# Gated short convolution and squared-ReLU MLP with RMS norms and residuals

A Trainium2 kernel in Tile, and a series of changes to it. Each change is traced through the code, then its result is given.

The kernel runs a gated short-convolution block and a squared-ReLU MLP, each with an RMS norm and a residual, over 512 tokens of width 2048. Apart from the first two, weight blocks of 2048 by 256 are multiplied either by `plain` in four steps or by `fast` in seven, a seven-product scheme on quarters, and the fp32 operands of the weight products are split into `hi` and `lo` parts for the tensor engine. Under `tc.manual_schedule()`, iteration i issues in code order the products of step i, the evacuation (`out`) of step i − 1, the additions of step i + 3, the operand split of step i + 2, and then the calls registered with `at(i, ...)`. In the pool `mw` the tags `c` and `xt` have two slots each and `q` has three, while activations travel between phases through DRAM tiles. The framework derives every wait from the order in which the code accesses the tiles.

## The inputs

The reference program's inputs, by name, type and shape:

~~~text
x: float32 [1, 512, 2048]
norm_mix: float32 [1, 2048]
norm_mlp: float32 [1, 2048]
mlp_w1: float32 [1, 2048, 8192]
mlp_w2: float32 [1, 8192, 2048]
conv_w_in: float32 [1, 2048, 6144]
conv_w: float32 [1, 3, 2048]
conv_w_out: float32 [1, 2048, 2048]
pool_w_in: float32 [0, 2048, 2048]
pool_w_group: float32 [0, 4, 512, 512]
pool_scale: float32 [0, 2048]
att_w_qkv: float32 [0, 2048, 6144]
att_q_norm: float32 [0, 128]
att_k_norm: float32 [0, 128]
att_rel_bias: float32 [0, 16, 513]
att_w_out: float32 [0, 2048, 2048]
ssm_a_re: float32 [0, 128, 64]
ssm_a_im: float32 [0, 128, 64]
ssm_log_dt: float32 [0, 128]
ssm_b_re: float32 [0, 128, 64, 16]
ssm_b_im: float32 [0, 128, 64, 16]
ssm_c_re: float32 [0, 128, 16, 64]
ssm_c_im: float32 [0, 128, 16, 64]
ssm_d: float32 [0, 2048]
ssm_w_glu: float32 [0, 2048, 4096]
~~~

## The kernel

This version passes the check below.

~~~python
from contextlib import ExitStack
import concourse.bass as bass
import concourse.tile as tile
from concourse import mybir
from concourse.masks import make_identity
from concourse._compat import with_exitstack
F32 = mybir.dt.float32
F32R = mybir.dt.float32r
AF = mybir.ActivationFunctionType
ALU = mybir.AluOpType
P = 128
D = 2048
S = 512
DFF = 8192
KT = D // P
NP = KT // 2
HS = S // 2
GC = 256
XC = 512
NG = D // GC
NCH = DFF // D
QK = 4
WARM = 22
RING = 3
LEAD = 2
RMS_EPS = 1e-6
Y11, T1, T2, Y22, T3, Y21, T4, Y12 = range(8)
PLACE = {Y11: 0, Y12: 1, Y21: 2, Y22: 3, T1: 4, T2: 5, T3: 6, T4: 7}
HOME = {Y11: 0, Y12: 1, T1: 1, Y21: 2, Y22: 3}
X11, S1, S2, S4, S3, X12, X22 = range(7)
@with_exitstack
def trunk_kernel(
    ctx: ExitStack,
    tc: tile.TileContext,
    x: bass.AP,
    norm_mix: bass.AP,
    norm_mlp: bass.AP,
    mlp_w1: bass.AP,
    mlp_w2: bass.AP,
    conv_w_in: bass.AP,
    conv_w: bass.AP,
    conv_w_out: bass.AP,
    out: bass.AP,
):
    nc = tc.nc
    x, out = x[0], out[0]
    w_in, w_out = conv_w_in[0], conv_w_out[0]
    w1, w2 = mlp_w1[0], mlp_w2[0]
    act, dve, pe = nc.scalar, nc.vector, nc.tensor
    dram = ctx.enter_context(tc.tile_pool(name="dram", bufs=1, space=bass.MemoryType.DRAM))
    cst = ctx.enter_context(tc.tile_pool(name="cst", bufs=1))
    wp = ctx.enter_context(tc.tile_pool(name="wp", bufs=2))
    psum = ctx.enter_context(tc.tile_pool(name="psum", bufs=8, space=bass.MemoryType.PSUM))
    x_res = dram.tile([NG, P, 2 * S], F32, name="x_res")
    x_mid = dram.tile([NG, P, 2 * S], F32, name="x_mid")
    gated = dram.tile([NP, P, 8, HS], F32, name="gated")
    normed = dram.tile([NP, P, 8, HS], F32, name="normed")
    hidden = [dram.tile([NP, P, 8, HS], F32, name=f"hidden{i}") for i in range(NCH)]
    ident = cst.tile([P, P], F32, name="ident")
    ones = cst.tile([P, P], F32, name="ones")
    par = cst.tile([P, P], F32, name="par")
    rbc = cst.tile([P, S], F32, name="rbc")
    ssq = cst.tile([P, S], F32, name="ssq")
    cst.tile([P, 80], F32, name="ahead")
    quart = [cst.tile([P, 4, NP, HS], F32R, name=f"q_{n}") for n in ("hi", "lo")]
    sums = [cst.tile([P, 2, NP, HS], F32R, name=f"t_{n}") for n in ("hi", "lo")]
    cst.tile([P, 16], F32, name="behind")
    last_sum = [cst.tile([P, NP, HS], F32R, name=f"u_{n}") for n in ("hi", "lo")]
    def form(i):
        if i == T4:
            return last_sum
        return [quart[n][:, HOME[i]] if i in HOME else sums[n][:, i == T3] for n in range(2)]
    def gain(which, kt):
        return par[:, which * KT + kt : which * KT + kt + 1]
    def tap(i, kt):
        return par[:, (2 + i) * KT + kt : (2 + i) * KT + kt + 1]
    def split(hi, lo, src):
        act.copy(hi, src)
        dve.tensor_tensor(out=lo, in0=src, in1=hi.bitcast(F32), op=ALU.subtract)
    def bank():
        return psum.tile([P, S], F32, tag="acc", name="acc")
    def token_factors(tile):
        total = bank()
        pe.matmul(total, ones, ssq, start=True, stop=True)
        m, t = tile("m"), tile("t")
        dve.tensor_scalar(m, total, 1.0 / D, RMS_EPS, op0=ALU.mult, op1=ALU.add)
        act.activation(t, m, AF.Sqrt)
        dve.reciprocal(rbc, t)
        dve.tensor_tensor(out=t, in0=rbc, in1=rbc, op=ALU.mult)
        dve.tensor_tensor(out=t, in0=t, in1=m, op=ALU.mult)
        dve.tensor_scalar(t, t, -0.5, 1.5, op0=ALU.mult, op1=ALU.add)
        dve.tensor_tensor(out=rbc, in0=rbc, in1=t, op=ALU.mult)
    def load(w, r0, c0):
        r = wp.tile([P, KT, GC], F32, tag="r", name="r")
        for k in range(0, KT, QK):
            src = w[r0 + k * P : r0 + (k + QK) * P, c0 : c0 + GC]
            nc.sync.dma_start(r[:, k : k + QK, :], src.rearrange("(k p) c -> p k c", p=P))
        return r
    def operand(src, shape):
        hi = wp.tile(shape, F32R, tag="whi", name="whi", bufs=RING)
        lo = wp.tile(shape, F32R, tag="wlo", name="wlo", bufs=RING)
        split(hi, lo, src)
        return hi, lo
    def plain_operand(r, k0):
        return operand(r[:, k0 : k0 + QK, :], [P, QK, GC])
    def plain_products(acc, w, k0, k_first):
        hi, lo = w
        js, ks = range(2), range(QK)
        for j, k in [(j, k) for k in ks for j in js] if k_first else [(j, k) for j in js for k in ks]:
            cs, kt = slice(j * P, (j + 1) * P), k0 + k
            a, b = (quart[i][:, kt % 2 * 2 : kt % 2 * 2 + 2, kt // 2, :] for i in range(2))
            pe.matmul(acc[j], hi[:, k, cs], a, start=kt == 0, stop=False)
            pe.matmul(acc[j], hi[:, k, cs], b, start=False, stop=False)
            pe.matmul(acc[j], lo[:, k, cs], a, start=False, stop=kt == KT - 1)
    def quarters(r):
        v = r.rearrange("p (k h) c -> p k h c", h=2)
        x11, x12, x21, x22 = v[:, :, 0, :P], v[:, :, 1, :P], v[:, :, 0, P:], v[:, :, 1, P:]
        shape = [P, NP, P]
        s_a = wp.tile(shape, F32, tag="s", name="s")
        s_b = wp.tile(shape, F32, tag="s", name="s")
        def tt(o, a, b, op=ALU.subtract):
            dve.tensor_tensor(out=o, in0=a, in1=b, op=op)
        add = {
            S1: lambda: tt(s_a, x21, x22, ALU.add),
            S2: lambda: tt(s_b, s_a, x11),
            S4: lambda: tt(s_a, x12, s_b),
            S3: lambda: tt(x21, x11, x21),
        }
        src = {X11: x11, S1: s_a, S2: s_b, S4: s_a, S3: x21, X12: x12, X22: x22}
        return add, {i: lambda t=t: operand(t, shape) for i, t in src.items()}
    def differences(q):
        def tt(o, a, b):
            dve.tensor_tensor(out=q[:, o, :], in0=q[:, a, :], in1=q[:, b, :], op=ALU.subtract)
        tt(slice(4, 8, 2), slice(1, 4, 2), slice(0, 2))
        tt(5, 3, 4)
        tt(7, 2, 5)
    steps = []
    between = {}
    def at(i, fn, *args):
        between.setdefault(i, []).append((fn, args))
    loads = []
    def new_block(w, r0, c0, n):
        box = {"start": len(steps), "end": len(steps) + n}
        at(loads[-2]["end"] - LEAD - 1 if len(loads) > 1 else -1, lambda: box.update(r=load(w, r0, c0)))
        loads.append(box)
        return box
    def tile_c(box):
        box["c"] = mw.tile([P, 2, S], F32, tag="c", name="c")
        return box["c"]
    def plain(w, r0, c0):
        box = new_block(w, r0, c0, KT // QK)
        def multiply(op, k0):
            if k0 == 0:
                box["acc"] = [bank() for _ in range(2)]
            plain_products(box["acc"], op, k0, k_first=True)
        def out(k0):
            if k0 == KT - QK:
                c = tile_c(box)
                for j in range(2):
                    act.copy(c[:, j, :], box["acc"][j])
        for k0 in range(0, KT, QK):
            steps.append((
                lambda: None,
                lambda k0=k0: plain_operand(box["r"], k0),
                lambda op, k0=k0: multiply(op, k0),
                lambda k0=k0: out(k0),
            ))
        return box
    def fast(w, r0, c0, late=False):
        box = new_block(w, r0, c0, 7)
        t0, t1 = slice(0, HS), slice(HS, S)
        def add(i):
            if "made" not in box:
                box["made"] = quarters(box["r"])
            if late and i in (S1, S2):
                if i == S2:
                    box["made"][0][S1]()
                    box["made"][0][S2]()
            else:
                box["made"][0].get(i, lambda: None)()
        def multiply(op, i):
            if i == X11:
                bx, by, bz = (bank()[:, :HS] for _ in range(3))
                box["acc"] = {X11: bx, S1: bz, S2: bx, S4: bz, S3: bx, X12: by, X22: bx}
            acc = box["acc"][i]
            hi, lo = op
            f_hi, f_lo = form(i)
            for k in range(NP):
                first, last = k == 0 and i in (X11, S1, X12), k == NP - 1
                pe.matmul(acc, hi[:, k, :], f_hi[:, k, :], start=first, stop=False, skip_group_check=True)
                pe.matmul(acc, hi[:, k, :], f_lo[:, k, :], start=False, stop=False, skip_group_check=True)
                pe.matmul(acc, lo[:, k, :], f_hi[:, k, :], start=False, stop=last, skip_group_check=True)
        def out(i):
            acc = box["acc"][i]
            c = tile_c(box) if i == X11 else box["c"]
            o = {
                X11: c[:, 0, t0], S1: c[:, 1, t1], S2: c[:, 0, t1], S4: c[:, 0, t1],
                S3: c[:, 1, t1], X12: c[:, 0, t0], X22: c[:, 1, t0],
            }[i]
            if i in (S4, S3, X12):
                dve.tensor_tensor(out=o, in0=acc, in1=o, op=ALU.add)
            else:
                act.copy(o, acc)
        for i in (X11, X12, S2, S1, S3, S4, X22) if late else range(7):
            steps.append((
                lambda i=i: add(i),
                lambda i=i: box["made"][1][i](),
                lambda op, i=i: multiply(op, i),
                lambda i=i: out(i),
            ))
        return box
    def tile_q(name):
        return mw.tile([P, 8, HS], F32, tag="q", name=name, bufs=3)
    def tile_x(name="xt"):
        return mw.tile([P, 2, 16 + S], F32, tag="xt", name=name)
    def fetch(box, src, i):
        box[i] = tile_q("f")
        nc.sync.dma_start(box[i], src[:, :, PLACE[i], :].rearrange("k p t -> p k t"))
    def settle(box, i):
        split(*form(i), box.pop(i))
    def fetch_pairs(box, src, k, n):
        box[k] = tile_q("f")
        for i in range(n):
            nc.sync.dma_start(box[k][:, 4 * i : 4 * i + 4, :], src[k + i, :, :4, :])
    def settle_pairs(box, k, n):
        f = box.pop(k).rearrange("p (k q) t -> p q k t", q=4)[:, :, :n, :]
        split(*(quart[i][:, :, k : k + n, :] for i in range(2)), f)
    def settle_last(box):
        split(*(quart[i][:, :, NP - 1, :] for i in range(2)), box["q"][:, :4, :])
    def pass_over(last, first, src):
        s, f, box = last["start"], first["start"], {}
        at(s - 2, fetch_pairs, box, src, 0, 2)
        at(s, fetch_pairs, box, src, 2, 2)
        at(s + 1, settle_pairs, box, 0, 2)
        at(s + 1, fetch_pairs, box, src, 4, 2)
        at(s + 2, settle_pairs, box, 2, 2)
        at(s + 3, settle_pairs, box, 4, 2)
        at(s + 3, fetch_pairs, box, src, 6, 1)
        at(f, settle_pairs, box, 6, 1)
        at(f, settle_last, last)
        box = {}
        at(f + 1, fetch, box, src, T2)
        at(f + 2, fetch, box, src, T3)
        at(f + 3, settle, box, T2)
        at(f + 3, fetch, box, src, T1)
        at(f + 3, settle, box, T3)
        at(f + 3, fetch, box, src, T4)
        at(f + 4, settle, box, T1)
        at(f + 6, settle, box, T4)
    def exchange(start, src, reads):
        box = {}
        for i in range(7):
            at(start + reads[i], fetch, box, src, i)
        for i, t in enumerate((2, 3, 4, 6, 9, 10, 11)):
            at(start + t, settle, box, i)
    wide = lambda t: t.unsqueeze(1).to_broadcast([P, 2, S])
    flat = lambda t: t.rearrange("p i t -> p (i t)")
    def tt(o, a, b, op):
        dve.tensor_tensor(out=o, in0=a, in1=b, op=op)
    def keep(box, dst):
        nc.sync.dma_start(dst, box["q"])
    def conv(n, box_c, box_v, d):
        e = box_v["end"]
        def product():
            tt(box_v["c"], box_c["c"], box_v["c"], ALU.mult)
        def factor():
            u = box_v["u"] = tile_x("u")
            dve.memset(u[:, :, 14:16], 0.0)
            tt(u[:, :, 16:], box_v["c"], wide(ssq), ALU.mult)
        def taps():
            u = box_v["u"]
            cv = box_v["cv"] = tile_x("cv")[:, :, :S]
            for j in range(2):
                act.activation(cv[:, j, :], u[:, j, 14 : 14 + S], AF.Copy, scale=tap(0, 2 * n + j))
                for i in (1, 2):
                    dve.scalar_tensor_tensor(
                        out=cv[:, j, :], in0=u[:, j, 14 + i : 14 + i + S], scalar=tap(i, 2 * n + j),
                        in1=cv[:, j, :], op0=ALU.mult, op1=ALU.add,
                    )
        at(e, product)
        at(e + d, factor)
        at(e + d + 1, taps)
    def gate(n, box_v, box, d):
        def product():
            q = box["q"] = tile_q("q")
            tt(box["c"], box["c"], box_v["cv"], ALU.mult)
            tt(q[:, :4, :].rearrange("p (i h) t -> p i (h t)", h=2), box["c"], wide(rbc), ALU.mult)
        at(box["end"] + d, product)
        at(box["end"] + d, lambda: differences(box["q"]))
        at(box["end"] + d + 1, keep, box, gated[n])
    def residual(n, box, d):
        def fetch_x():
            box["x"] = tile_x()[:, :, :S]
            nc.sync.dma_start(box["x"], x_res[n].rearrange("p (i t) -> p i t", i=2))
        def product():
            q, xt = tile_q("q"), box["x"]
            box["q"] = q
            tt(xt, box["c"], xt, ALU.add)
            for j in range(2):
                act.activation(
                    q[:, 2 * j : 2 * j + 2, :].rearrange("p h t -> p (h t)"), xt[:, j, :], AF.Copy,
                    scale=gain(1, 2 * n + j),
                )
            differences(q)
        def rest():
            xt, c = box["x"], box["c"]
            nc.sync.dma_start(x_mid[n].rearrange("p (i t) -> p i t", i=2), xt)
            act.activation(c, xt, AF.Square)
            for j in range(2):
                if n + j == 0:
                    tt(ssq, c[:, 0, :], c[:, 1, :], ALU.add)
                elif n:
                    tt(ssq, ssq, c[:, j, :], ALU.add)
        at(box["start"] + 1, fetch_x)
        at(box["end"] + d, product)
        at(box["end"] + d + 1, keep, box, normed[n])
        at(box["end"] + d + 1, rest)
    def squared_relu(n, box):
        def product():
            c = box["c"]
            q = box["q"] = tile_q("q")
            dve.scalar_tensor_tensor(out=c, in0=c, scalar=0.0, in1=wide(rbc), op0=ALU.max, op1=ALU.mult)
            act.activation(q[:, :4, :].rearrange("p q t -> p (q t)"), flat(c), AF.Square)
        at(box["end"] + 2, product)
        at(box["end"] + 3, lambda: differences(box["q"]))
        at(box["end"] + 4, keep, box, hidden[n // NP][n % NP])
    def add_up(ch, n, box):
        def fetch_x():
            box["x"] = tile_x()[:, :, :S]
            nc.sync.dma_start(box["x"], x_mid[n].rearrange("p (i t) -> p i t", i=2))
        def product():
            tt(box["c"], box["c"], box["x"], ALU.add)
        def finish():
            c = box["c"]
            o = tile_q("o").rearrange("p a t -> p (a t)")[:, : S // P * GC]
            o = o.rearrange("p (b c) -> p b c", b=S // P)
            for b in range(0, S // P, 2):
                pt = bank()
                for i in range(2):
                    for j in range(2):
                        pe.transpose(
                            pt[:, i * GC + j * P : i * GC + (j + 1) * P],
                            c[:, j, (b + i) * P : (b + i + 1) * P], ident,
                        )
                act.copy(o[:, b : b + 2, :].rearrange("p b c -> p (b c)"), pt)
            nc.sync.dma_start(out[:, n * GC : (n + 1) * GC].rearrange("(b p) c -> p b c", p=P), o)
        if ch < NCH - 1:
            at(box["end"] + 1, lambda: nc.gpsimd.dma_start(x_mid[n], flat(box["c"]), accum_op=ALU.add))
        else:
            at(box["start"] + 2, fetch_x)
            at(box["end"] + 2, product)
            at(box["end"] + 4, finish)
    parts = [D, 2 * D, 0]
    with tc.tile_pool(name="xin", bufs=2) as xin:
        rows = xin.tile([5 * KT, P], F32, name="rows", bufs=1)
        dve.memset(ones, 1.0)
        dve.memset(rows, 0.0)
        make_identity(nc, ident)
        act.dma_start(rows[:KT], norm_mix[0].rearrange("(k p) -> k p", p=P))
        act.dma_start(rows[KT : 2 * KT], norm_mlp[0].rearrange("(k p) -> k p", p=P))
        act.dma_start(rows[2 * KT :], conv_w[0].rearrange("t (k p) -> (t k) p", p=P))
        warm = bank()
        for _ in range(WARM):
            pe.matmul(warm[:, :P], ones, ones, start=True, stop=True)
        pc = bank()
        pe.transpose(pc[:, : 5 * KT], rows, ident[: 5 * KT, : 5 * KT])
        dve.tensor_copy(par[:, : 5 * KT], pc[:, : 5 * KT])
        acc_n = [[bank() for _ in range(2)] for _ in range(2)]
        r_n = [wp.tile([P, KT, GC], F32, tag="r", name="r") for _ in range(2)]
        XK = XC // P
        for c in range(D // XC):
            xn = xin.tile([P, S // P, XC], F32, tag="xn", name="xn")
            for b in range(S // P):
                nc.sync.dma_start(
                    xn[:, b, :], x[b * P : (b + 1) * P, c * XC : (c + 1) * XC]
                )
            for i in range(2):
                src = w_in[c * XC : (c + 1) * XC, parts[i] : parts[i] + GC]
                nc.sync.dma_start(
                    r_n[i][:, c * XK : (c + 1) * XK, :], src.rearrange("(k p) c -> p k c", p=P)
                )
            for j in range(0, XK, 2):
                xs = xin.tile([P, 2, S], F32, tag="xs", name="xs")
                for i in range(2):
                    kt = c * XK + j + i
                    pt = bank()
                    for b in range(S // P):
                        pe.transpose(
                            pt[:, b * P : (b + 1) * P], xn[:, b, (j + i) * P : (j + i + 1) * P], ident
                        )
                    hi, lo = (quart[n][:, 2 * i : 2 * i + 2, kt // 2, :] for n in range(2))
                    pt = pt.rearrange("p (h t) -> p h t", h=2)
                    act.activation(hi, pt, AF.Copy, scale=gain(0, kt))
                    dve.scalar_tensor_tensor(
                        out=lo, in0=pt, scalar=gain(0, kt), in1=hi.bitcast(F32),
                        op0=ALU.mult, op1=ALU.subtract,
                    )
                    dve.tensor_copy(xs[:, i, :].rearrange("p (h t) -> p h t", h=2), pt)
                    if kt == 0:
                        act.activation(ssq, xs[:, i, :], AF.Square)
                    else:
                        sq = xin.tile([P, S], F32, tag="sq", name="sq")
                        act.activation(sq, xs[:, i, :], AF.Square)
                        tt(ssq, ssq, sq, ALU.add)
                nc.sync.dma_start(x_res[(c * XK + j) // 2], flat(xs))
            for i in range(2):
                plain_products(acc_n[i], plain_operand(r_n[i], c * XK), c * XK, k_first=c == 0)
        token_factors(lambda name: xin.tile([P, S], F32, tag="sq", name=name))
        tt(ssq, rbc, rbc, ALU.mult)
    mw = ctx.enter_context(tc.tile_pool(name="mw", bufs=2, reuse_waits="tile"))
    def early():
        for i in range(2):
            c = tile_c(boxes[i])
            for j in range(2):
                act.copy(c[:, j, :], acc_n[i][j])
    def normed_quarter(box, i):
        for k in range(NP):
            act.activation(box[i][:, k, :], box[i][:, k, :], AF.Copy, scale=gain(0, 2 * k + (i in (Y21, Y22))))
    boxes = [{"end": 0}, {"end": 0}]
    at(0, early)
    trios = []
    for n in range(NG):
        trio = []
        for i in range(3):
            if n == 0 and i < 2:
                trio.append(boxes[i])
            elif (n, i) in ((0, 2), (1, 0), (NG - 1, 2)):
                trio.append(plain(w_in, 0, parts[i] + n * GC))
            else:
                trio.append(fast(w_in, 0, parts[i] + n * GC, late=(n, i) == (1, 1)))
            if i == 1:
                conv(n, *trio, 0 if n in (0, NG - 1) else 2)
        gate(n, *trio[1:], 0 if n in (0, NG - 1) else 2)
    in_last = trio[2]
    x_q = x_res.rearrange("n p (q t) -> n p q t", q=4)
    hb = {}
    def fetch_h(i):
        hb[i] = tile_q("f")
        nc.sync.dma_start(hb[i], x_q[:, :, PLACE[i], :].rearrange("k p t -> p k t"))
    def difference(o, a, b):
        tt(hb[o], hb[a], hb[b], ALU.subtract)
    def settle_h(i, o):
        split(*form(o), hb.pop(i))
    at(0, fetch_h, Y12)
    at(0, fetch_h, Y11)
    at(1, normed_quarter, hb, Y12)
    at(1, normed_quarter, hb, Y11)
    at(1, fetch_h, Y22)
    at(2, difference, Y11, Y12, Y11)
    at(2, normed_quarter, hb, Y22)
    at(3, difference, Y12, Y22, Y12)
    at(3, settle_h, Y12, T3)
    at(4, difference, Y22, Y22, Y11)
    at(5, fetch_h, Y21)
    at(5, lambda: split(*form(T2), hb[Y22]))
    at(7, normed_quarter, hb, Y21)
    at(8, settle_h, Y11, T1)
    at(9, difference, Y21, Y21, Y22)
    at(10, settle_h, Y21, T4)
    at(in_last["start"] - 9, fetch_h, Y12)
    at(in_last["start"] - 6, normed_quarter, hb, Y12)
    at(in_last["start"] - 4, settle_h, Y12, Y12)
    for n in range(NG):
        if n in (0, NG - 1):
            box = plain(w_out, 0, n * GC)
        else:
            box = fast(w_out, 0, n * GC, late=n == 1)
        if n == 0:
            pass_over(in_last, box, gated)
        if n == NG - 1:
            back = {}
            at(box["start"] - 8, fetch, back, gated, Y12)
            at(box["start"] - 4, settle, back, Y12)
        residual(n, box, 0 if n >= NG - 2 else 2)
    for n in range(DFF // GC):
        last, box = box, fast(w1, 0, n * GC, late=n == 1) if n else plain(w1, 0, n * GC)
        if n == 0:
            pass_over(last, box, normed)
            at(box["start"] + 2, token_factors, lambda name: tile_x(name)[:, 0, :S])
        if n == DFF // GC - 1:
            exchange(box["start"], hidden[0], (-2, -1, 2, 3, 4, 5, 6))
        squared_relu(n, box)
    for ch in range(NCH):
        if ch:
            exchange(box["start"], hidden[ch], (-2, -1, 0, 2, 3, 4, 6))
        for n in range(NG):
            box = fast(w2, ch * D, n * GC)
            add_up(ch, n, box)
    def extra(i):
        for fn, args in between.get(i, ()):
            fn(*args)
    with tc.manual_schedule():
        extra(-1)
        made = []
        for i in range(-LEAD - 1, len(steps)):
            if i >= 0:
                steps[i][2](made.pop(0))
            if i >= 1:
                steps[i - 1][3]()
            if i + LEAD + 1 < len(steps):
                steps[i + LEAD + 1][0]()
            if 0 <= i + LEAD < len(steps):
                made.append(steps[i + LEAD][1]())
            if i >= 0:
                extra(i)
        steps[-1][3]()
        for i in range(len(steps), max(between) + 1):
            extra(i)
_INS = [
    "x", "norm_mix", "norm_mlp", "mlp_w1", "mlp_w2", "conv_w_in", "conv_w", "conv_w_out",
]
_OUTS = [((1, S, D), "float32")]
def kernel(**inputs):
    import numpy as _np
    import concourse.bacc as _bacc
    import concourse.tile as _tile
    from concourse import mybir as _mybir
    from concourse.bass_utils import run_bass_kernel_spmd as _run
    nc = _bacc.Bacc("TRN2", target_bir_lowering=False, num_devices=1, dynamic_dma_scratch_size=1024)
    arrays, args = {}, []
    for name in _INS:
        a = _np.ascontiguousarray(inputs[name])
        arrays[f"in_{name}_dram"] = a
        args.append(nc.dram_tensor(f"in_{name}_dram", a.shape, _mybir.dt.from_np(a.dtype), kind="ExternalInput").ap())
    for i, (shape, dtype) in enumerate(_OUTS):
        dt = _mybir.dt.from_np(_np.dtype(dtype))
        args.append(nc.dram_tensor(f"out_{i}_dram", shape, dt, kind="ExternalOutput").ap())
    with _tile.TileContext(nc) as tc:
        trunk_kernel(tc, *args)
    r = _run(nc, [arrays], core_ids=[0])
    got = tuple(r.results[0][f"out_{i}_dram"] for i in range(len(_OUTS)))
    return got[0]
~~~

## The check

Each version is built for the chip and then run in the instruction-level simulator with its race detector on. The run must end, and the outputs must be finite and agree with the reference within bounds. A version can fail by a data race (a PSUM bank conflict among them), a semaphore race, a deadlock, NaN or inf, wrong values, a read of memory that it has not written, or a refusal by the build. The simulator fills memory that was never written with NaN and refuses most reads of bytes that still belong to an earlier tile. Tile gives a tile its slot at its first write; tiles of one tag take their slots in the order in which the code first writes them, while other ready work may be reordered; a deadlock over slots is found when the kernel is built.

## Change 1, to the kernel above

~~~diff
--- before.py
+++ after.py
@@ -52,7 +52,7 @@
     wp = ctx.enter_context(tc.tile_pool(name="wp", bufs=2))
     psum = ctx.enter_context(tc.tile_pool(name="psum", bufs=8, space=bass.MemoryType.PSUM))
     x_res = dram.tile([NG, P, 2 * S], F32, name="x_res")
-    x_mid = dram.tile([NG, P, 2 * S], F32, name="x_mid")
+    x_mid = [dram.tile([NG, P, 2 * S], F32, name=f"x_mid{i}") for i in range(NCH)]
     gated = dram.tile([NP, P, 8, HS], F32, name="gated")
     normed = dram.tile([NP, P, 8, HS], F32, name="normed")
     hidden = [dram.tile([NP, P, 8, HS], F32, name=f"hidden{i}") for i in range(NCH)]
@@ -304,7 +304,7 @@
             differences(q)
         def rest():
             xt, c = box["x"], box["c"]
-            nc.sync.dma_start(x_mid[n].rearrange("p (i t) -> p i t", i=2), xt)
+            nc.sync.dma_start(x_mid[0][n].rearrange("p (i t) -> p i t", i=2), xt)
             act.activation(c, xt, AF.Square)
             for j in range(2):
                 if n + j == 0:
@@ -327,7 +327,7 @@
     def add_up(ch, n, box):
         def fetch_x():
             box["x"] = tile_x()[:, :, :S]
-            nc.sync.dma_start(box["x"], x_mid[n].rearrange("p (i t) -> p i t", i=2))
+            nc.sync.dma_start(box["x"], x_mid[ch][n].rearrange("p (i t) -> p i t", i=2))
         def product():
             tt(box["c"], box["c"], box["x"], ALU.add)
         def finish():
@@ -344,11 +344,11 @@
                         )
                 act.copy(o[:, b : b + 2, :].rearrange("p b c -> p (b c)"), pt)
             nc.sync.dma_start(out[:, n * GC : (n + 1) * GC].rearrange("(b p) c -> p b c", p=P), o)
+        at(box["start"] + 2, fetch_x)
+        at(box["end"] + 2, product)
         if ch < NCH - 1:
-            at(box["end"] + 1, lambda: nc.gpsimd.dma_start(x_mid[n], flat(box["c"]), accum_op=ALU.add))
+            at(box["end"] + 3, lambda: nc.sync.dma_start(x_mid[ch + 1][n], flat(box["c"])))
         else:
-            at(box["start"] + 2, fetch_x)
-            at(box["end"] + 2, product)
             at(box["end"] + 4, finish)
     parts = [D, 2 * D, 0]
     with tc.tile_pool(name="xin", bufs=2) as xin:
~~~

The change replaces the single `x_mid` by `NCH` DRAM tiles, so that each pass of `add_up` fetches from `x_mid[ch]`, adds on the vector engine and, in all passes but the last, stores to `x_mid[ch + 1]`, without the accumulating DMA. Two things are to be checked: whether every `x_mid[ch][n]` is written before `fetch_x` reads it, and whether the two `xt` slots and two `c` slots cover the added fetches and later stores.

`rest` stores `x_mid[0][n]` for all eight `n` in the `w_out` loop, and `fetch_x` belongs to the later `w2` loop. A `w2` block starting at step s ends at s + 7 and stores `flat(box["c"])`, all 1024 columns, to `x_mid[ch + 1][n]` at s + 10. The block that fetches it starts 56 steps later and reads at s + 58. Both access one DRAM tile, store first in code order, so the tracked dependency makes the fetch wait for the completed store. The names `x_mid0` to `x_mid3` belong to four separate DRAM tiles.

An `xt` tile lives from s + 2 to `product` at s + 9. The next block's `fetch_x` also falls at s + 9 and is registered afterwards, so two slots cover it.

A `c` tile is first written by the `X11` `out` at s + 1 and last read by the store at s + 10, or by `finish` at s + 11. The next two `c` tiles begin at s + 8 and s + 15, so the third finds the first released.

Verdict: it passes the check.

Result: the version passed the check.

## Change 2, to the kernel above

~~~diff
--- before.py
+++ after.py
@@ -430,7 +430,10 @@
                 trio.append(fast(w_in, 0, parts[i] + n * GC, late=(n, i) == (1, 1)))
             if i == 1:
                 conv(n, *trio, 0 if n in (0, NG - 1) else 2)
-        gate(n, *trio[1:], 0 if n in (0, NG - 1) else 2)
+        if n:
+            gate(n, *trio[1:], 0 if n == NG - 1 else 2)
+        else:
+            first_trio = trio
     in_last = trio[2]
     x_q = x_res.rearrange("n p (q t) -> n p q t", q=4)
     hb = {}
~~~

The change calls `gate` only for `n` above zero and, for the first trio, only keeps the list under the name `first_trio`. Two things are to be checked: whether `gated[0]` is written before `fetch_pairs` and `fetch` read it in `pass_over`, and whether the `c` and `cv` tiles of the first trio give back their slots in time for later tiles of their tags.

`gated[0]` has one writer in the code: `keep`, which `gate` registers with `gated[n]`. For `n` equal to 0 the new branch only binds `first_trio`, and no later line reads that name. `gate` therefore fills `gated[1]` to `gated[7]`. `pass_over(in_last, box, gated)` registers `fetch_pairs, box, src, 0, 2` at `s - 2`, and its first DMA copies `src[0, :, :4, :]`, four quarters of `gated[0]`. No store stands before it, so there is no producer to wait for. The DMA reads DRAM that was never written, which the simulator holds as NaN.

The third box of the first trio writes its `c` in iteration 4, and without `gate` nothing reads it. Its `cv` likewise ends with `taps` at step 1. Their last accesses come no later than `gate` would have made them, so both slots return and the build goes through.

The run then breaks at that first fetch. A chip would take whatever bytes HBM held there, which is equally wrong.

Verdict: it produces NaN or inf.

Result: the version produced NaN or inf.

~~~text
NonfiniteError: gated_68 has 131072 nan elements, 100%
~~~

## Change 3, on top of change 1

~~~diff
--- before.py
+++ after.py
@@ -67,9 +67,9 @@
     cst.tile([P, 16], F32, name="behind")
     last_sum = [cst.tile([P, NP, HS], F32R, name=f"u_{n}") for n in ("hi", "lo")]
     def form(i):
-        if i == T4:
+        if i == T3:
             return last_sum
-        return [quart[n][:, HOME[i]] if i in HOME else sums[n][:, i == T3] for n in range(2)]
+        return [quart[n][:, HOME[i]] if i in HOME else sums[n][:, i == T4] for n in range(2)]
     def gain(which, kt):
         return par[:, which * KT + kt : which * KT + kt + 1]
     def tap(i, kt):
@@ -227,6 +227,13 @@
         split(*(quart[i][:, :, k : k + n, :] for i in range(2)), f)
     def settle_last(box):
         split(*(quart[i][:, :, NP - 1, :] for i in range(2)), box["q"][:, :4, :])
+    def fetch_most(box, src, i):
+        box[i] = tile_q("f")
+        nc.sync.dma_start(box[i][:, : NP - 1, :], src[: NP - 1, :, PLACE[i], :].rearrange("k p t -> p k t"))
+    def settle_most(box, i):
+        split(*(f[:, : NP - 1, :] for f in form(i)), box.pop(i)[:, : NP - 1, :])
+    def settle_rest(last, i):
+        split(*(f[:, NP - 1, :] for f in form(i)), last["q"][:, PLACE[i], :])
     def pass_over(last, first, src):
         s, f, box = last["start"], first["start"], {}
         at(s - 2, fetch_pairs, box, src, 0, 2)
@@ -234,19 +241,23 @@
         at(s + 1, settle_pairs, box, 0, 2)
         at(s + 1, fetch_pairs, box, src, 4, 2)
         at(s + 2, settle_pairs, box, 2, 2)
+        at(s + 2, fetch_pairs, box, src, 6, 1)
         at(s + 3, settle_pairs, box, 4, 2)
-        at(s + 3, fetch_pairs, box, src, 6, 1)
+        sums = {}
+        at(s + 3, fetch_most, sums, src, T2)
         at(f, settle_pairs, box, 6, 1)
         at(f, settle_last, last)
-        box = {}
-        at(f + 1, fetch, box, src, T2)
-        at(f + 2, fetch, box, src, T3)
-        at(f + 3, settle, box, T2)
-        at(f + 3, fetch, box, src, T1)
-        at(f + 3, settle, box, T3)
-        at(f + 3, fetch, box, src, T4)
-        at(f + 4, settle, box, T1)
-        at(f + 6, settle, box, T4)
+        at(f, fetch_most, sums, src, T3)
+        at(f + 1, settle_most, sums, T2)
+        at(f + 1, settle_rest, last, T2)
+        at(f + 1, fetch_most, sums, src, T4)
+        at(f + 2, settle_most, sums, T3)
+        at(f + 2, settle_rest, last, T3)
+        at(f + 2, fetch_most, sums, src, T1)
+        at(f + 3, settle_most, sums, T4)
+        at(f + 3, settle_rest, last, T4)
+        at(f + 4, settle_most, sums, T1)
+        at(f + 4, settle_rest, last, T1)
     def exchange(start, src, reads):
         box = {}
         for i in range(7):
@@ -430,7 +441,10 @@
                 trio.append(fast(w_in, 0, parts[i] + n * GC, late=(n, i) == (1, 1)))
             if i == 1:
                 conv(n, *trio, 0 if n in (0, NG - 1) else 2)
-        gate(n, *trio[1:], 0 if n in (0, NG - 1) else 2)
+        if n:
+            gate(n, *trio[1:], 0 if n == NG - 1 else 2)
+        else:
+            first_trio = trio
     in_last = trio[2]
     x_q = x_res.rearrange("n p (q t) -> n p q t", q=4)
     hb = {}
@@ -450,16 +464,17 @@
     at(2, normed_quarter, hb, Y22)
     at(3, difference, Y12, Y22, Y12)
     at(3, settle_h, Y12, T3)
+    at(3, fetch_h, Y21)
     at(4, difference, Y22, Y22, Y11)
-    at(5, fetch_h, Y21)
     at(5, lambda: split(*form(T2), hb[Y22]))
     at(7, normed_quarter, hb, Y21)
     at(8, settle_h, Y11, T1)
+    gate(0, *first_trio[1:], 4)
     at(9, difference, Y21, Y21, Y22)
     at(10, settle_h, Y21, T4)
     at(in_last["start"] - 9, fetch_h, Y12)
-    at(in_last["start"] - 6, normed_quarter, hb, Y12)
-    at(in_last["start"] - 4, settle_h, Y12, Y12)
+    at(in_last["start"] - 5, normed_quarter, hb, Y12)
+    at(in_last["start"] - 3, settle_h, Y12, Y12)
     for n in range(NG):
         if n in (0, NG - 1):
             box = plain(w_out, 0, n * GC)
~~~

The change swaps the homes of `T3` and `T4`, has `pass_over` fetch seven pairs of each sum and take the eighth from `last["q"]`, and moves `gate(0)` and some neighbouring calls. Two things are to be checked: whether three `q` slots suffice while `last["q"]` lives until `settle_rest` of `T1`, and whether `gate(0)` frees its `c` tile before the block at step 8 needs a slot.

In the first call `s` is 141 and `f` is 145. At 145 the `product` of `gate(7)`, registered first, takes a `q` slot beside pair 6 and `T2`, which makes three. `settle_pairs` of 6 then frees one for `T3`. At 146 `T2` gives way to `T4`, at 147 `T3` to `T1`, at 148 `T4` leaves, and at 149 `T1` and `last["q"]` leave. In the second call the `q` of `residual(6)` at 191 joins pairs 0 and 2, again three, and pair 0 is settled at 192 before pair 4 is fetched. The forms settled at 146, 149, 147 and 148 are read by `S2`, `S1`, `S3` and `X22` at 151, 152, 153 and 155.

`gate(0, *first_trio[1:], 4)` places `product` at 8, behind the `settle_h` that releases `Y11`'s `q` slot. The first trio's `c` dates from iteration 4 and the next plain block's from iteration 8, which fills both slots. `product` at 8 is the last reader of the first, and the `out` of step 8 needs a slot only in iteration 9.

Verdict: it passes the check.

Result: the version passed the check.

## Change 4, to the kernel above

~~~diff
--- before.py
+++ after.py
@@ -450,8 +450,8 @@
     at(2, normed_quarter, hb, Y22)
     at(3, difference, Y12, Y22, Y12)
     at(3, settle_h, Y12, T3)
+    at(3, fetch_h, Y21)
     at(4, difference, Y22, Y22, Y11)
-    at(5, fetch_h, Y21)
     at(5, lambda: split(*form(T2), hb[Y22]))
     at(7, normed_quarter, hb, Y21)
     at(8, settle_h, Y11, T1)
~~~

The change moves the fetch of `Y21` into `hb` from step 5 to step 3, just after `Y12` is settled into `T3`. Two things are to be checked: whether the `q` tile of `gate(0)` at step 4 can get one of the three slots while `Y11`, `Y22` and `Y21` are held, and whether its `c` tile is released before the block at step 8 needs that slot.

`Y12` and `Y11` take two `q` slots at step 0, and `Y22` takes the third at step 1. `settle_h` of `Y12` at step 3 gives one back, and `fetch_h` of `Y21`, now next in the code, takes it. `Y11` is last read by `settle_h` at 8, `Y22` by `difference` at 9 and `Y21` by `settle_h` at 10. At step 4 `product` of `gate(0)` writes a new `q` in its second `tt`, and all three slots are held.

That `tt` runs on VectorE inside `tc.manual_schedule()`, and the Trainium skill's page "PSUM — Partial Sum Buffer" calls this engine's queue strict FIFO. The subtractions in `split` that end `Y11` and `Y21`, and the `difference` that ends `Y22`, stand behind the waiting `tt`. The `tt` waits for a slot, and each slot waits for work behind the `tt`. The build finds this deadlock.

The first trio's `c` tile is an input of the same `tt`, so it is not released before step 8 either. The circle is already closed at `q`.

Verdict: it deadlocks.

Result: the version deadlocked.

~~~text
DeadlockException: Deadlock detected!
Tile q_815 (needed by I-817, InstTensorTensor from kernel.py::259) is waiting for a slot of tag 'q' (without tag= or offset=, a tile's tag is its name) of pool 'mw' (bufs=3); all of that tag's slots are held by f_652, f_710, f_780.
If the tiles on a line above must be live at the same time, raise bufs= for their tag or give some of them another tag.
  line 528, in kernel: with _tile.TileContext(nc) as tc:
~~~

## Change 5, on top of change 3

~~~diff
--- before.py
+++ after.py
@@ -469,12 +469,11 @@
     at(5, lambda: split(*form(T2), hb[Y22]))
     at(7, normed_quarter, hb, Y21)
     at(8, settle_h, Y11, T1)
-    gate(0, *first_trio[1:], 4)
     at(9, difference, Y21, Y21, Y22)
     at(10, settle_h, Y21, T4)
     at(in_last["start"] - 9, fetch_h, Y12)
-    at(in_last["start"] - 5, normed_quarter, hb, Y12)
-    at(in_last["start"] - 3, settle_h, Y12, Y12)
+    at(in_last["start"] - 6, normed_quarter, hb, Y12)
+    at(in_last["start"] - 4, settle_h, Y12, Y12)
     for n in range(NG):
         if n in (0, NG - 1):
             box = plain(w_out, 0, n * GC)
~~~

The change deletes the call of `gate` for `first_trio` and moves the scaling and settling of the last `Y12` one step earlier. Two things are to be checked: whether `gated[0]` is written before `pass_over` reads it, and whether `settle_h` of `Y12` overwrites the home it shares with `T1` only after the last fast input block has read `T1`.

`keep` with `gated[n]`, registered by `gate`, is the only store into `gated`. In the version it starts from, the loop calls `gate` for `n` of 1 to 7 and binds `first_trio` for 0, and the deleted line was the only reader of that name. Nothing now writes `gated[0]`. `pass_over(in_last, box, gated)` runs `fetch_pairs, box, src, 0, 2` in iteration 139, and its first DMA reads `src[0, :, :4, :]`. No writer precedes it in the code, so nothing is waited for, and it reads the NaN that fills unwritten DRAM. On a chip, stale HBM bytes would spoil pair 0 in the same way.

The last fast input block covers steps 134 to 140, and its `S1` products read `T1` at 135. `Y12` is fetched at 132 and scaled at 135 inside its own `q` tile. `settle_h` overwrites the shared home at 137, after that read, and the plain block reads it from 141. This place holds, and the run fails on the unwritten pair.

Verdict: it produces NaN or inf.

Result: the version produced NaN or inf.

~~~text
NonfiniteError: gated_71 has 131072 nan elements, 100%
~~~

## Change 6, on top of change 1

~~~diff
--- before.py
+++ after.py
@@ -262,10 +262,9 @@
     def conv(n, box_c, box_v, d):
         e = box_v["end"]
         def product():
-            tt(box_v["c"], box_c["c"], box_v["c"], ALU.mult)
-        def factor():
             u = box_v["u"] = tile_x("u")
             dve.memset(u[:, :, 14:16], 0.0)
+            tt(box_v["c"], box_c["c"], box_v["c"], ALU.mult)
             tt(u[:, :, 16:], box_v["c"], wide(ssq), ALU.mult)
         def taps():
             u = box_v["u"]
@@ -277,8 +276,7 @@
                         out=cv[:, j, :], in0=u[:, j, 14 + i : 14 + i + S], scalar=tap(i, 2 * n + j),
                         in1=cv[:, j, :], op0=ALU.mult, op1=ALU.add,
                     )
-        at(e, product)
-        at(e + d, factor)
+        at(e + d, product)
         at(e + d + 1, taps)
     def gate(n, box_v, box, d):
         def product():
~~~

The change merges `factor` into `product` in `conv`, so that both multiplications run at `e + d` where the first ran at `e`. Two things are to be checked: whether `box_c["c"]` is released in time for the next block's `tile_c` at `e + 1` with two `c` slots, and whether `u` is fully written before `taps` reads it at `e + d + 1`.

For the second trio `e` is 15 and `d` is 2. `box_c["c"]` is first written in iteration 8 and `box_v["c"]` in iteration 9, which fills both `c` slots. Both are now last read in `product` at 17. Step 15 is `X11` of the next fast block, and its `out` in iteration 16 writes a third `c` with `act.copy(o, acc)`.

That copy waits for a slot. Later in iteration 16, `split` for the operand of step 18 puts `act.copy(hi, src)` behind it on ScalarE. The Trainium skill's page "PSUM — Partial Sum Buffer" calls the ScalarE and VectorE queues strict FIFO. VectorE's subtraction into `lo` waits for that `hi`, and `product` of 17 stands behind the subtraction. The copy waits for `product` and `product` for the copy, so the build finds a deadlock.

`u` is no part of it: `memset` covers columns 14 and 15 and the last `tt` covers 16 onward, both ahead of `taps` at 18, which reads from 14.

Verdict: it deadlocks.

Result: the version deadlocked.

~~~text
DeadlockException: Deadlock detected!
Tile r_1318 (needed by I-1319, InstDMACopy from kernel.py::97) is waiting for a slot of tag 'r' (without tag= or offset=, a tile's tag is its name) of pool 'wp' (bufs=2); all of that tag's slots are held by r_1089, r_854.
Tile c_1211 (needed by I-1212, InstTensorCopy from kernel.py::203) is waiting for a slot of tag 'c' (without tag= or offset=, a tile's tag is its name) of pool 'mw' (bufs=2); all of that tag's slots are held by c_956, c_989.
If the tiles on a line above must be live at the same time, raise bufs= for their tag or give some of them another tag.
  line 526, in kernel: with _tile.TileContext(nc) as tc:
~~~

## Change 7, on top of change 1

~~~diff
--- before.py
+++ after.py
@@ -201,7 +201,7 @@
                 dve.tensor_tensor(out=o, in0=acc, in1=o, op=ALU.add)
             else:
                 act.copy(o, acc)
-        for i in (X11, X12, S2, S1, S3, S4, X22) if late else range(7):
+        for i in (X11, X12, S1, S2, S4, S3, X22) if late else range(7):
             steps.append((
                 lambda i=i: add(i),
                 lambda i=i: box["made"][1][i](),
~~~

The change reorders the seven steps of a late `fast` block to `X11, X12, S1, S2, S4, S3, X22`, leaving `add` as it was. Two things are to be checked: whether `s_a` holds the sum `S1` when the operand of step `S1` is split, and whether `T1` and the other forms are settled before the steps that now read them.

In a late block starting at step b, `S1` is now step b + 2 and `S2` step b + 3. Iteration b calls `add` for step b + 3, which makes `s_a` and `s_b`, and then splits the operand of step b + 2, so `s_a` holds the sum `S1`. `S4` overwrites it only in iteration b + 1. `T1` is settled at 8 for step 10 and at 149 for step 151, and `T2` at 5 for step 11. Both places hold.

`box["acc"]` gives the bank `bx` to `X11`, `S2`, `S3` and `X22`. The `out` of a step runs one iteration later, after the products of the following step. The new order puts `X22` directly behind `S3`. In iteration b + 6, `multiply` first accumulates `X22` into `bx` with `start` false, and only then does `out` of `S3` add `bx` to `c[:, 1, t1]`. That quarter receives the `X22` product as well.

Three late blocks exist, one each for `w_in`, `w_out` and `w1`, and each yields one wrong quarter, so the output values are wrong.

Verdict: it gives wrong values.

Result: the version gave wrong values.

~~~text
output 0 (1, 512, 2048): relative error 3.194e-01 (under 2e-2 is asked for); farthest at (0, 490, 997): 37.841251373291016 for -2.435059070587158
~~~

## Change 8, on top of change 3

~~~diff
--- before.py
+++ after.py
@@ -441,10 +441,7 @@
                 trio.append(fast(w_in, 0, parts[i] + n * GC, late=(n, i) == (1, 1)))
             if i == 1:
                 conv(n, *trio, 0 if n in (0, NG - 1) else 2)
-        if n:
-            gate(n, *trio[1:], 0 if n == NG - 1 else 2)
-        else:
-            first_trio = trio
+        gate(n, *trio[1:], 5 if n == 0 else 0 if n == NG - 1 else 2)
     in_last = trio[2]
     x_q = x_res.rearrange("n p (q t) -> n p q t", q=4)
     hb = {}
@@ -469,7 +466,6 @@
     at(5, lambda: split(*form(T2), hb[Y22]))
     at(7, normed_quarter, hb, Y21)
     at(8, settle_h, Y11, T1)
-    gate(0, *first_trio[1:], 4)
     at(9, difference, Y21, Y21, Y22)
     at(10, settle_h, Y21, T4)
     at(in_last["start"] - 9, fetch_h, Y12)
~~~

The change calls `gate` for the first trio inside the loop again, with a delay of 5 instead of 4, so its product is registered at step 9. Two things are to be checked: whether the first trio's `c` tile is released before `out` of step 8 needs one of the two `c` slots, and whether a `q` slot is free for the product among the `hb` tiles.

The third box of the first trio writes its `c` in iteration 4, when `out` of step 3 runs, and that tile is last read in `product` of `gate(0)`, now at 4 + 5 = 9. The plain block of steps 4 to 7 writes its `c` in iteration 8 and keeps it until `conv` at 15. Both slots are held. Step 8 is `X11` of the late block, and its `out` stands in iteration 9 ahead of `extra(9)`.

Its `act.copy(o, acc)` waits for a slot. Behind it on ScalarE is `act.copy(hi, src)` for the operand of step 11. VectorE's subtraction waits for that `hi`, and `product` stands behind the subtraction. Both queues are strict FIFO, as the Trainium skill's page "PSUM — Partial Sum Buffer" states. The copy waits for `product` and `product` for the copy, which is the deadlock.

Among the `q` tiles, `settle_h` at 8 has ended `Y11`, leaving `Y22` and `Y21`. The third slot is free, so the circle lies in `c` alone.

Verdict: it deadlocks.

Result: the version deadlocked.

~~~text
DeadlockException: Deadlock detected!
Tile c_982 (needed by I-983, InstTensorCopy from kernel.py::203) is waiting for a slot of tag 'c' (without tag= or offset=, a tile's tag is its name) of pool 'mw' (bufs=2); all of that tag's slots are held by c_811, c_949.
If the tiles on a line above must be live at the same time, raise bufs= for their tag or give some of them another tag.
  line 539, in kernel: with _tile.TileContext(nc) as tc:
~~~

## Change 9, on top of change 1

~~~diff
--- before.py
+++ after.py
@@ -67,9 +67,9 @@
     cst.tile([P, 16], F32, name="behind")
     last_sum = [cst.tile([P, NP, HS], F32R, name=f"u_{n}") for n in ("hi", "lo")]
     def form(i):
-        if i == T4:
+        if i == T3:
             return last_sum
-        return [quart[n][:, HOME[i]] if i in HOME else sums[n][:, i == T3] for n in range(2)]
+        return [quart[n][:, HOME[i]] if i in HOME else sums[n][:, i == T4] for n in range(2)]
     def gain(which, kt):
         return par[:, which * KT + kt : which * KT + kt + 1]
     def tap(i, kt):
@@ -227,6 +227,13 @@
         split(*(quart[i][:, :, k : k + n, :] for i in range(2)), f)
     def settle_last(box):
         split(*(quart[i][:, :, NP - 1, :] for i in range(2)), box["q"][:, :4, :])
+    def fetch_most(box, src, i):
+        box[i] = tile_q("f")
+        nc.sync.dma_start(box[i][:, : NP - 1, :], src[: NP - 1, :, PLACE[i], :].rearrange("k p t -> p k t"))
+    def settle_most(box, i):
+        split(*(f[:, : NP - 1, :] for f in form(i)), box.pop(i)[:, : NP - 1, :])
+    def settle_rest(last, i):
+        split(*(f[:, NP - 1, :] for f in form(i)), last["q"][:, PLACE[i], :])
     def pass_over(last, first, src):
         s, f, box = last["start"], first["start"], {}
         at(s - 2, fetch_pairs, box, src, 0, 2)
@@ -430,7 +437,10 @@
                 trio.append(fast(w_in, 0, parts[i] + n * GC, late=(n, i) == (1, 1)))
             if i == 1:
                 conv(n, *trio, 0 if n in (0, NG - 1) else 2)
-        gate(n, *trio[1:], 0 if n in (0, NG - 1) else 2)
+        if n:
+            gate(n, *trio[1:], 0 if n == NG - 1 else 2)
+        else:
+            first_trio = trio
     in_last = trio[2]
     x_q = x_res.rearrange("n p (q t) -> n p q t", q=4)
     hb = {}
@@ -450,16 +460,17 @@
     at(2, normed_quarter, hb, Y22)
     at(3, difference, Y12, Y22, Y12)
     at(3, settle_h, Y12, T3)
+    at(3, fetch_h, Y21)
     at(4, difference, Y22, Y22, Y11)
-    at(5, fetch_h, Y21)
     at(5, lambda: split(*form(T2), hb[Y22]))
     at(7, normed_quarter, hb, Y21)
     at(8, settle_h, Y11, T1)
+    gate(0, *first_trio[1:], 4)
     at(9, difference, Y21, Y21, Y22)
     at(10, settle_h, Y21, T4)
     at(in_last["start"] - 9, fetch_h, Y12)
-    at(in_last["start"] - 6, normed_quarter, hb, Y12)
-    at(in_last["start"] - 4, settle_h, Y12, Y12)
+    at(in_last["start"] - 5, normed_quarter, hb, Y12)
+    at(in_last["start"] - 3, settle_h, Y12, Y12)
     for n in range(NG):
         if n in (0, NG - 1):
             box = plain(w_out, 0, n * GC)
~~~

The change swaps the homes of `T3` and `T4`, adds three helpers, postpones `gate(0)` to step 8, fetches `Y21` earlier and settles the last `Y12` later, with `pass_over` unchanged. Two things are to be checked: whether `gate(0)` obtains a `q` slot and frees its `c` tile in time, and whether each settle into the swapped homes falls between the last old read and first new one.

At step 3 `settle_h` of `Y12` frees a `q` slot and `Y21` takes it, so `Y11`, `Y22` and `Y21` hold all three. At 8 `settle_h` of `Y11`, registered ahead of `gate(0, *first_trio[1:], 4)`, returns one, and `product` takes it. `product` is also the last reader of the first trio's `c`, and the late block's first `out` needs that slot in iteration 9.

`T3` now lies in `last_sum` and `T4` in `sums[n][:, 1]`, disjoint regions of equal shape handed out only by `form`. The first settles at 3 and 10 precede the reads at 12 and 14. The last fast input block reads them at 138 and 140, `pass_over` settles them at 148 and 151, and the late output block reads at 153 and 155. For `normed` these are 188, 198, 203 and 190, 201, 205. In `exchange` from b they are b + 4, b + 9, b + 11 and b + 6, b + 11, b + 13. `Y12` settles at 138, between the `T1` read at 135 and step 141.

Verdict: it passes the check.

Result: the version passed the check.
